# Two-layer block: latent attention, gated recurrence, convolution, gated merge, feed-forward

A Trainium2 kernel in Tile, and a series of changes to it. Each change is traced through the code, then its result is given.

Each of two layers normalises `xT`, runs dense projections, and mixes three branches before an output projection and a feed-forward part. A dense projection fetches fp32 weights, `piece` splits them into `whi` on ScalarE and `wlo` on VectorE, and `mm3` accumulates three matmuls in a PSUM tile. The list `dense` orders head tiles, gate tiles and merge tiles. After each entry the four generators in `streams` advance at their own start and rate, and `needs` drains a branch before the first merge that multiplies it. Tile orders all accesses and gives out slots, among them seven of tag "u" in `t4` (left-out lines give that tag also to `ybhi`, `yblo`, `ychi`, `yclo` and both `mix["sum"]` tiles, and give merges 0 to 7 PSUM tiles of tag "acc" and the later merges tiles of tag "hx"), two each for the PSUM tags "acc", "mx" and "hx", and fifteen for "gate".

## The inputs

The reference program's inputs, by name, type and shape:

~~~text
x: float32 [1, 256, 1024]
meta: float32 [16, 1024]
norm1_g: float32 [2, 1024]
w_in: float32 [2, 1024, 6560]
conv_w: float32 [2, 31, 512]
conv_b: float32 [2, 512]
conv_ln_g: float32 [2, 512]
conv_ln_b: float32 [2, 512]
w_conv_out: float32 [2, 512, 1024]
q_a_norm_g: float32 [2, 256]
w_uq: float32 [2, 256, 768]
kv_a_norm_g: float32 [2, 128]
w_ukv: float32 [2, 128, 1024]
q_norm_g: float32 [2, 96]
k_norm_g: float32 [2, 96]
w_attn_out: float32 [2, 512, 1024]
hgrn_lb_logits: float32 [2, 512]
hgrn_norm_g: float32 [2, 512]
w_hgrn_out: float32 [2, 512, 1024]
w_out: float32 [2, 1024, 1024]
norm2_g: float32 [2, 1024]
w_ff1: float32 [2, 1024, 4096]
w_ff2: float32 [2, 4096, 1024]
~~~

## The kernel

This version passes the check below. Parts that the changes do not touch are left out, as marked.

~~~python
from contextlib import ExitStack, contextmanager
import numpy as np
import concourse.bass as bass
import concourse.tile as tile
from concourse import mybir
from concourse._compat import with_exitstack
from concourse.masks import make_identity
F32 = mybir.dt.float32
F32R = mybir.dt.float32r
BF16 = mybir.dt.bfloat16
U8 = mybir.dt.uint8
AF = mybir.ActivationFunctionType
ALU = mybir.AluOpType
AX = mybir.AxisListType
P = 128
D = 1024
SEQ = 256
NM = 16
L = SEQ + NM
DEPTH = 2
EPS = 1e-6
CLAMP = 1.0 - 1e-6
KD = D // P
CT = 4
CK = 31
NH = 8
NOPE = 64
ROPE = 32
QK = NOPE + ROPE
VD = 64
HH = 4
FF = 4 * D
KF = FF // P
AHEAD = 500
LAG, INTO = 3, 4
NGATE = 15
NLAT = 8
BRANCHES = (1, 2, 0)
ORDER = "cffiiggccc"
WIN = (0, NM, NM + P)
WROWS = (NM, P, P)
N_HEAD_TILES = 28
C_CONV, C_CQ, C_CKV, C_KR = 0, 1024, 1280, 1408
C_HQ, C_HF, C_HI, C_HG, C_GATE = 1440, 1952, 2464, 2976, 3488
def win_tiles():
    t = [("kr", 0, C_KR, ROPE), ("kv", 0, C_CKV, P)]
    t += [("cq", j, C_CQ + P * j, P) for j in range(2)]
    t += [("q", h, C_HQ + P * h, P) for h in range(HH)]
    groups = {"c": [[("gt", c, C_CONV + 512 + P * c, P), ("a", c, C_CONV + P * c, P)] for c in range(CT)]}
    for kind, c0 in (("f", C_HF), ("i", C_HI), ("g", C_HG)):
        groups[kind] = [[(kind, h, c0 + P * h, P) for h in (h0, h0 + 1)] for h0 in (0, 2)]
    for kind in ORDER:
        t += groups[kind].pop(0)
    for b in BRANCHES:
        t += [("gate", (b, m), C_GATE + D * b + P * m, P) for m in range(KD)]
    return t
PP = {}
# ... lines 58 to 62 left out
NPP = _n
NHALF = PP["n1g"][0]
CC = {}
# ... lines 66 to 70 left out
NCC = _n
@with_exitstack
def block_kernel(ctx, tc, xT_d, pp_d, cc_d, win_d, wuq_d, wukv_d, wbr_d, wout_d, wff1_d, wff2_d, out_d):
    nc = tc.nc
    pe, act, dve, pool = nc.tensor, nc.scalar, nc.vector, nc.gpsimd
    MUL, ADD, SUB = ALU.mult, ALU.add, ALU.subtract
    const = ctx.enter_context(tc.tile_pool(name="const", bufs=1))
    resid = ctx.enter_context(tc.tile_pool(name="resid", bufs=1))
    wsp = ctx.enter_context(tc.tile_pool(name="wsp", bufs=3))
    actp = ctx.enter_context(tc.tile_pool(name="actp", bufs=2))
    small = ctx.enter_context(tc.tile_pool(name="small", bufs=4))
    ps_acc = ctx.enter_context(tc.tile_pool(name="ps_acc", bufs=2, space=bass.MemoryType.PSUM))
    ps_mx = ctx.enter_context(tc.tile_pool(name="ps_mx", bufs=2, space=bass.MemoryType.PSUM))
    ps_hx = ctx.enter_context(tc.tile_pool(name="ps_hx", bufs=2, space=bass.MemoryType.PSUM))
    ps_pt = ctx.enter_context(tc.tile_pool(name="ps_pt", bufs=1, space=bass.MemoryType.PSUM))
    ps_sm = ctx.enter_context(tc.tile_pool(name="ps_sm", bufs=1, space=bass.MemoryType.PSUM))
    def fetch(src, n=1024):
        raw = wsp.tile([P, 1024], F32, name="wraw", tag="wraw")
        nc.sync.dma_start(out=raw[:, :n], in_=src[:, :n])
        return raw
    xT = resid.tile([P, KD, L], F32, name="xT")
    pp = const.tile([P, DEPTH, NPP], F32, name="pp")
    with tc.high_priority(offset=2 * AHEAD):
        nc.scalar.dma_start(out=pp, in_=pp_d)
        for j in range(4):
# ... lines 96 to 98 left out
    pph = const.tile([P, DEPTH, NHALF], F32, name="pph")
    dve.tensor_scalar(out=pph, in0=pp[:, :, :NHALF], scalar1=0.5, scalar2=None, op0=MUL)
    ident = const.tile([P, P], F32, name="ident")
    make_identity(nc, ident)
    ident4 = const.tile([P, ROPE], F32, name="ident4")
    for b in range(4):
        pool.tensor_copy(out=ident4[ROPE * b:ROPE * (b + 1), :], in_=ident[ROPE * b:ROPE * (b + 1), ROPE * b:ROPE * (b + 1)])
    ones = const.tile([P, P], F32, name="ones")
    pool.memset(ones, 1.0)
    pickl = const.tile([P, 2], F32, name="pickl")
# ... lines 109 to 112 left out
    selc = const.tile([P, 32], F32, name="selc")
    pool.memset(selc, 0.0)
    pool.memset(selc[:, 0:1], 1.0 / 512.0)
    mhalf = const.tile([P, 24], F32, name="mhalf")
    pool.memset(mhalf, -0.5)
    omean = const.tile([P, 1], F32, name="omean")
    pool.memset(omean, 1.0 / D)
    sel96 = const.tile([P, 2, 32], F32, name="sel96")
# ... lines 121 to 123 left out
    d0 = const.tile([P, L], F32, name="d0")
# ... lines 125 to 127 left out
    hpad = const.tile([P, CT, CK - 1 + L], F32, name="hpad")
    pool.memset(hpad[:, :, 0:CK - 1], 0.0)
    cs = const.tile([P, L], F32, name="cs")
    rope = const.tile([P, 2, 3, ROPE], F32, name="rope")
    own = const.tile([P, NH], F32, name="own")
    dve.reduce_sum(out=own, in_=ident.rearrange("p (h k) -> p h k", h=NH), axis=AX.X)
    spread8 = const.tile([NM, P], F32, name="spread8")
    pool.tensor_copy(out=spread8.rearrange("p (h k) -> p h k", h=NH), in_=ident[:NM, :NM].unsqueeze(1).broadcast_to([NM, NH, NM]))
    identb = const.tile([P, P], BF16, name="identb")
    causal = const.tile([P, P], BF16, name="causal")
    causal2 = const.tile([P, 2 * (NM + P)], BF16, name="causal2")
    pool.memset(causal2, 0.0)
    zeros = const.tile([P, P], BF16, name="zeros")
    pool.memset(zeros, 0.0)
    masks = const.tile([P, 5 * P], U8, name="masks")
    def load_constants(unit):
        nc.scalar.dma_start(out=cs, in_=cc_d[:, CC["cs"][0]:CC["cs"][0] + L])
        nc.scalar.dma_start(out=rope, in_=cc_d[:, CC["tc"][0]:CC["tc"][0] + 6 * ROPE])
        o = CC["causal"][0]
        stage = unit("stage").rearrange("p h t -> p (h t)")
        nc.scalar.dma_start(out=stage[:, :6 * P], in_=cc_d[:, o:o + 6 * P])
        pool.tensor_copy(out=causal, in_=stage[:, :P])
        for j in range(2):
            o = j * (NM + P) + NM
            pool.tensor_copy(out=causal2[:, o:o + P], in_=stage[:, :P])
        pool.tensor_copy(out=masks, in_=stage[:, P:6 * P])
        pool.tensor_copy(out=identb, in_=ident)
    mask_b = masks[:, 0:2 * P].rearrange("p (h t) -> p h t", h=2)
    mask_l = {8 << j: masks[:, (2 + j) * P:(3 + j) * P] for j in range(3)}
    def par(l, name, j=0, n=1):
        o = PP[name][0] + j
        return pp[:, l, o:o + n]
    def hpar(l, name, j=0, n=1):
        o = PP[name][0] + j
        return pph[:, l, o:o + n]
    def psum_acc():
        return ps_acc.tile([P, 512], F32, name="acc", tag="acc")
    def psum_mx():
        return ps_mx.tile([P, 512], F32, name="mx", tag="mx")
    def psum_hx():
        return ps_hx.tile([P, 512], F32, name="hx", tag="hx")
    def psum_pt():
        return ps_pt.tile([P, 512], F32, name="pt", tag="pt")
    def psum_sm():
        return ps_sm.tile([P, 512], F32, name="sm", tag="sm")
    newest, dense_mms, begun = {}, [], []
    def piece(src, raw=None):
        with tc.high_priority(offset=AHEAD):
            raw = raw or fetch(src)
            hi = wsp.tile([P, 1024], F32R, name="whi", tag="whi", bufs=4)
            cast = act.copy(out=hi, in_=raw)
            begun.append(len(dense_mms))
            if len(begun) > LAG:
                tc.add_manual_dep(cast.ins, dense_mms[begun[-1 - LAG] + INTO].name,
                                  mybir.DependencyInfo(mybir.DependencyClass.NoSync, mybir.DependencyReason.DATA), reason="lead")
            lo = wsp.tile([P, 1024], F32R, name="wlo", tag="wlo", bufs=4)
            newest["lo"] = dve.tensor_tensor(out=lo, in0=raw, in1=hi.bitcast(F32), op=SUB).ins
        return hi, lo
    def split(hi, lo, src):
        act.copy(out=hi, in_=src)
        dve.tensor_tensor(out=lo, in0=src, in1=hi.bitcast(F32), op=SUB)
    def mm3(out, whi, wlo, xhi, xlo, start, stop):
        dense_mms.append(pe.matmul(out, whi, xhi, start=start, stop=False).ins)
        pe.matmul(out, wlo, xhi, start=False, stop=False)
        pe.matmul(out, whi, xlo, start=False, stop=stop)
    @contextmanager
    def together():
        traced = nc.cur_bb.bb.instructions
        last = traced[-1]
        yield
        start = next(k for k in reversed(range(len(traced))) if traced[k] is last) + 1
        mms = [i for i in traced[start:] if i.engine == last_pe]
        for a, b in zip(mms, mms[1:]):
            tc.add_manual_dep(b, a.name, mybir.DependencyInfo(mybir.DependencyClass.NoSync, mybir.DependencyReason.DATA),
                              reason="together")
    last_pe = mybir.EngineType.PE
    def rsqrt(out, src, n):
        pool.tensor_tensor(out=out, in0=src, in1=mhalf[:out.shape[0], :n], op=ALU.pow)
    def spread_rows(r, dst, wins, t0):
        n = len(wins)
        dg = small.tile([P, 3, P], F32, name="dg", tag="dg", bufs=1)
        dve.tensor_tensor(
            out=dg[:, :n, :], in0=ident.unsqueeze(1).broadcast_to([P, n, P]),
            in1=r.unsqueeze(2).broadcast_to([P, n, P]), op=MUL)
        with together():
            for j, (w, a, b) in enumerate(wins):
                pe.matmul(dst[:, a - t0:b - t0], ones, dg[:, j, a - w:b - w], start=True, stop=True)
    WALL = ((0, 0, 128), (NM, 128, 144), (NM + P, 144, 272))
    def rms_spread(sq, wcol, wins, t0, rtile=None):
        sm = psum_sm()
        n = len(wins)
        with together():
            for j, (w, _, _) in enumerate(wins):
                pe.matmul(sm[:, j:j + 1], sq[:, w:w + P], wcol, start=True, stop=True)
        me = small.tile([P, 4], F32, name="me", tag="me")
        dve.tensor_scalar(out=me[:, :n], in0=sm[:, :n], scalar1=EPS, scalar2=None, op0=ADD)
        r = rtile if rtile is not None else small.tile([P, 4], F32, name="r", tag="r")
# ... lines 225 to 228 left out
    ssum = resid.tile([P, L], F32, name="ssum")
    wkr = resid.tile([P, KD, ROPE], F32, name="wkr")
    def add_square(dst, x, k):
        if k == 0:
            act.activation(out=dst, in_=x, func=AF.Square)
        else:
            n = x.shape[1]
            q = small.tile([P, L], F32, name="sqx", tag="sqx", bufs=1)
            act.activation(out=q[:, :n], in_=x, func=AF.Square)
            dve.tensor_tensor(out=dst, in0=dst, in1=q[:, :n], op=ADD)
    def scaled_input(l):
        return (actp.tile([P, KD, L], F32R, name="xghi", tag="ahi"), actp.tile([P, KD, L], F32R, name="xglo", tag="alo"))
    def scale_input(xg, l, k):
        ins = act.activation(out=xg[0][:, k, :], in_=xT[:, k, :], func=AF.Copy, scale=par(l, "n1g", k))
        dve.scalar_tensor_tensor(out=xg[1][:, k, :], in0=xT[:, k, :], scalar=par(l, "n1g", k),
                                 in1=xg[0][:, k, :].bitcast(F32), op0=MUL, op1=SUB)
        return ins
    lb = const.tile([P, 8, HH], F32, name="lb")
    z0, z1 = par(0, "lbz", 0, HH), par(1, "lbz", 0, HH)
# ... lines 248 to 258 left out
    for l in range(DEPTH):
        last = l == DEPTH - 1
        T0 = NM if last else 0
        N = L - T0
        qtiles = (1, 2) if last else (0, 1, 2)
        if l == 0:
            xg = scaled_input(0)
# ... lines 266 to 269 left out
        hhi = actp.tile([P, KD, L], F32R, name="hhi", tag="ahi")
        hlo = actp.tile([P, KD, L], F32R, name="hlo", tag="alo")
        r1 = small.tile([P, 4], F32, name="r1", tag="r1", bufs=1)
        rb = rms_spread(ssum, omean, WALL, 0, rtile=r1)
        def normed(k):
            h32 = row("h32", "mr", 2)
            dve.scalar_tensor_tensor(out=h32, in0=xT[:, k, :], scalar=par(l, "n1g", k), in1=rb[:, :L], op0=MUL, op1=MUL)
            split(hhi[:, k, :], hlo[:, k, :], h32)
        mixer = tc.tile_pool(name=f"mixer{l}", bufs=1)
        mp = mixer.__enter__()
        t4p = tc.tile_pool(name=f"t4_{l}", bufs=7)
        t4 = t4p.__enter__()
        gpool = tc.tile_pool(name=f"gates{l}", bufs=NGATE)
        gp = gpool.__enter__()
        m2pool = tc.tile_pool(name=f"m2_{l}", bufs=1)
        m2p = m2pool.__enter__()
        rowpool = tc.tile_pool(name=f"row_{l}", bufs=1)
        rowp = rowpool.__enter__()
        def unit(name, dt=F32):
            return t4.tile([P, HH, L], dt, name=name, tag="u")
        hwpool = tc.tile_pool(name=f"hw_{l}", bufs=3)
        hwp = hwpool.__enter__()
        def pair(name):
            return hwp.tile([P, 2, L], F32, name=name, tag="hw")
        def half(name, tag, bufs):
            return m2p.tile([P, 512], F32, name=name, tag=tag, bufs=bufs)
        def row(name, tag, bufs):
            return rowp.tile([P, L], F32, name=name, tag=tag, bufs=bufs)
        rows = lambda w: (NM if w == 0 else P)
        for k in range(KD):
            normed(k)
        if l == 0:
            with tc.issue_after(scaled.ins):
                load_constants(unit)
        by_head = lambda t: t.rearrange("p (h t) -> p h t", h=HH)
        tiles = win_tiles()
        def win_acc(j, n0):
            hi, lo = piece(win_d[l, j], first["kv"] if l == 0 and j == 1 else None)
            xh, xl = xg if j < NLAT else (hhi, hlo)
            ps = psum_hx() if j < NLAT and j % 2 == 0 else psum_acc()
            for k in range(KD):
                o = k * P
                mm3(ps[:, :L - n0], hi[:, o:o + P], lo[:, o:o + P], xh[:, k, n0:], xl[:, k, n0:],
                    k == 0, k == KD - 1)
            return ps
# ... lines 315 to 322 left out
        def rope_keys(j):
            with tc.high_priority(offset=AHEAD):
                raw = first["kr"] if l == 0 else fetch(win_d[l, j], KD * ROPE)
                by_term = raw[:, :KD * ROPE].rearrange("p (k j) -> p k j", k=KD)
                dve.tensor_tensor(out=wkr, in0=by_term, in1=par(l, "n1g", 0, KD).unsqueeze(2).broadcast_to([P, KD, ROPE]), op=MUL)
            ps = psum_hx()
            for k in range(KD):
                b = k % 4 * ROPE
                pe.matmul(ps[b:b + ROPE, :L], wkr[:, k, :], xT[:, k, :], start=(k < 4), stop=(k >= 4))
            act.copy(out=krT, in_=ps[:, :L])
        def head_tile(j):
            kind, i, _, _ = tiles[j]
            if kind == "kr":
                rope_keys(j)
                return
            n0 = T0 if kind in ("q", "g") else 0
            ps = win_acc(j, n0)[:, :L - n0]
            with tc.high_priority(offset=200):
                take(kind, i, ps, n0)
# ... lines 342 to 373 left out
        scr = [actp.tile([P, 2, HH, L], F32, name=f"scr{t}", tag=t) for t in ("ahi", "alo")]
# ... lines 375 to 377 left out
        def latent_steps():
# ... lines 379 to 391 left out
            ra = mp.tile([P, 4, 6], F32, name="ra")
# ... lines 393 to 400 left out
            kr = mp.tile([P, 4, 3, ROPE], F32, name="kr")
            krr = mp.tile([P, 3, 2, ROPE], F32, name="krr")
            dve.tensor_tensor(out=kr[:, 0], in0=sm[:, 32:32 + 3 * ROPE].rearrange("p (w j) -> p w j", w=3),
                              in1=r1[:, 0:3].unsqueeze(2).broadcast_to([P, 3, ROPE]), op=MUL)
            krs = mp.tile([P, 2, 3], F32, name="krs")
# ... lines 406 to 440 left out
            rq = mp.tile([P, 2, 3, NH], F32, name="rq")
# ... lines 442 to 453 left out
            kvm = m2p.tile([P, 2, NH, NM], F32R, name="kvm", tag="k", bufs=3)
# ... lines 455 to 458 left out
            rcs = small.tile([P, 1], F32, name="rcs", tag="rcs")
            dve.tensor_copy(out=rcs, in_=rcm[:, 0:1])
            mla.update(qT=qT, kT=kT, vv=vv, rq=rq)
            for w in range(3):
# ... lines 463 to 481 left out
                ks = small.tile([P, 4, NH], F32, name="ks", tag="ks")
# ... lines 483 to 501 left out
        def attention_steps():
# ... lines 503 to 508 left out
            def finish(w, po):
                r = rows(w)
                split(ybhi[:, :, WIN[w]:WIN[w] + r], yblo[:, :, WIN[w]:WIN[w] + r], po[:, :, :r])
            maxs = {w: small.tile([P, 4, NH], F32, name="mxs", tag="mxs") for w in qtiles}
            metas = {w: small.tile([P, NH, NM], F32, name="pm", tag="pm", bufs=2) for w in (1, 2)}
# ... lines 514 to 546 left out
            def scores(w, hs):
                nk, n = WIN[w] + P, len(hs)
                s = psum_mx()
                out = [s[:, j * nk:(j + 1) * nk] for j in range(n)]
                if n == 2:
                    pe.matmul(s[:, :2 * nk], identb, causal2, start=True, stop=False)
                for j, (h, sh) in enumerate(zip(hs, out)):
                    pe.matmul(sh, qT[h // 4][:, h % 4, WIN[w]:WIN[w] + P], kT[h // 4][:, h % 4, :nk],
                              start=(n == 1), stop=(j == 1))
                if n == 1:
                    pe.matmul(out[0][:, nk - P:], identb, causal, start=False, stop=True)
                return out
            def weights(w, hs, out):
                nk, mx, sl = WIN[w] + P, maxs[w], slice(hs[0], hs[-1] + 1)
                for h, sh in zip(hs, out):
                    dve.reduce_max(out=mx[:, 0, h:h + 1], in_=sh, axis=AX.X)
                dve.scalar_tensor_tensor(out=mx[:, 1, sl], in0=mx[:, 0, sl], scalar=-1.0, in1=rq[:, 1, w, sl], op0=MUL, op1=MUL)
                ps = []
                for h, sh in zip(hs, out):
                    pr = row("pr", "pr", 4)[:, :nk]
                    with tc.issue_after(sig["ln"].ins):
                        act.activation(out=pr, in_=sh, func=AF.Exp, scale=rq[:, 1, w, h:h + 1],
                                       bias=mx[:, 1, h:h + 1], accum_out=mx[:, 2, h:h + 1])
                    ps.append(pr)
                dve.reciprocal(out=mx[:, 3, sl], in_=mx[:, 2, sl])
                for h, pr in zip(hs, ps):
# ... lines 573 to 576 left out
            def turn(w, hs, ps):
                c = hs[0] // 2
                pt = state["pt"] if w == 2 and hs[0] % 2 else psum_pt()
                state["pt"] = pt
                by_key = pt[:, :2 * w * P].rearrange("p (h w t) -> p h w t", h=2, w=w)
# ... lines 582 to 589 left out
            def turned(w, c, pt, a, b):
                if (w, c) not in pts_of:
                    pts_of[w, c] = half("pts", "at", 2)
                act.copy(out=pts_of[w, c][:, a:b], in_=pt[:, a:b])
            def values(w, c):
                pts = pts_of[w, c]
                if c is None:
                    return meta_values(w, pts)
                if c == 0:
                    po_of[w] = by_pair(psum_sm())
                    pe.matmul(po_of[w], zeros, causal.unsqueeze(1).broadcast_to([P, NH // 2, P]), start=True, stop=False)
                by_key = pts[:, :2 * w * P].rearrange("p (h w t) -> p h w t", h=2, w=w)
                for kw in range(w):
                    for j in (0, 1):
                        h = 2 * c + j
                        pe.matmul(place(po_of[w], h, P), vv[kw + 1][:, h * VD:(h + 1) * VD], by_key[:, j, kw, :],
                                  start=False, stop=False)
                if w == 1 and c == NH // 2 - 1:
                    meta_values(w, pts[:, 2 * P:3 * P])
            def meta_values(w, ptm):
                for c in range(NH // 2):
                    pe.matmul(po_of[w][:, c, :], vv[0][:, c * P:(c + 1) * P], ptm[:, :P], start=False, stop=(c == NH // 2 - 1))
                state["whole"] = w
            units = [(1, (2 * c, 2 * c + 1)) for c in range(NH // 2)] + [(2, (h,)) for h in range(NH)]
            nu = len(units)
            ready, due = {}, []
            for i in range(-2, nu + 2):
                yield
                now = scored = None
                with together():
                    if 0 <= i < nu:
                        now = turn(*units[i], ready.pop(i))
# ... lines 622 to 639 left out
        def hgrn_steps():
# ... lines 641 to 644 left out
            for hp in range(2):
                lf = pair("lf")
                lff = lf.rearrange("p h t -> p (h t)")
                dve.tensor_scalar(out=lf, in0=kk[:, 2 * hp:2 * hp + 2, :], scalar1=CLAMP, scalar2=None, op0=ALU.min)
                with tc.issue_after(sig["f"].ins):
                    sig["ln"] = act.activation(out=lff, in_=lff, func=AF.Ln, scale=-1.0, bias=1.0)
                for h in range(2):
# ... lines 652 to 654 left out
            for w in (1, 2):
                pool.memset(at[w], 0.0)
            own32 = lambda h: slice(ROPE * h, ROPE * h + NM)
            at[0] = mp.tile([P, NM], F32, name="at0")
            atm = mp.tile([P, SEQ], F32, name="atm")
# ... lines 660 to 664 left out
            et = small.tile([P, 6, HH], F32, name="et", tag="et", bufs=1)
            for hp in range(2):
                hs2 = slice(2 * hp, 2 * hp + 2)
                kk2, qq2, bb2 = kk[:, hs2, :], qq[:, hs2, :], bb[:, hs2, :]
                blk = lambda t, n: flat2(t).rearrange("p (b n) -> p b n", n=n)
                dd, ep, en = pair("dd"), pair("ep"), pair("en")
                b8 = blk(bb2, 8)
                dve.tensor_tensor(out=blk(dd, 8), in0=b8, in1=b8[:, :, 3:4].broadcast_to([P, 68, 8]), op=SUB)
                act.activation(out=flat2(ep), in_=flat2(dd), func=AF.Exp)
                act.activation(out=flat2(en), in_=flat2(dd), func=AF.Exp, scale=-1.0)
                dve.tensor_tensor(out=flat2(ep), in0=flat2(qq2), in1=flat2(ep), op=MUL)
                dve.tensor_tensor(out=flat2(en), in0=flat2(kk2), in1=flat2(en), op=MUL)
                ps = psum_hx().rearrange("p (w h t) -> p w h t", w=2, h=2)
                for w in (1, 2):
                    for h in range(2):
                        pe.matmul(ps[:, w - 1, h, :], en[:, h, WIN[w]:WIN[w] + P], ep[:, h, WIN[w]:WIN[w] + P],
                                  start=True, stop=True)
                for w in (1, 2):
                    dve.copy_predicated(out=at[w][:, hs2, :], mask=mask_b, data=ps[:, w - 1, :, :])
                if not last:
                    ps0 = psum_hx()
                    for h in range(2):
                        o = own32(2 * hp + h)
                        pe.matmul(ps0[o, :NM], en[:, h, :NM], ep[:, h, :NM], start=True, stop=True)
                    for h in range(2):
                        o = own32(2 * hp + h)
                        dve.copy_predicated(out=at[0][o, :], mask=mask_b[o, 0, o], data=ps0[o, :NM])
                yield
                for hs in (8, 16, 32):
                    o = 0 if hs == 8 else NM
                    nb = (L - o) // (2 * hs)
                    vb = lambda t: t[:, :, o:].rearrange("p h (b n) -> p h b n", n=2 * hs)
                    dl, ql, kl = pair("dl"), pair("ql"), pair("kl")
                    pool.memset(kl, 0.0)
                    dve.tensor_tensor(out=vb(dl), in0=vb(bb2), in1=vb(bb2)[:, :, :, hs - 1:hs].broadcast_to([P, 2, nb, 2 * hs]), op=SUB)
                    act.activation(out=vb(dl)[:, :, :, hs:], in_=vb(dl)[:, :, :, hs:], func=AF.Exp)
                    act.activation(out=vb(dl)[:, :, :, :hs], in_=vb(dl)[:, :, :, :hs], func=AF.Exp, scale=-1.0)
                    qlc = ql[:, :, :nb * hs].rearrange("p h (b n) -> p h b n", n=hs)
                    dve.tensor_tensor(out=qlc, in0=vb(qq2)[:, :, :, hs:], in1=vb(dl)[:, :, :, hs:], op=MUL)
                    dve.tensor_tensor(out=vb(kl)[:, :, :, :hs], in0=vb(kk2)[:, :, :, :hs], in1=vb(dl)[:, :, :, :hs], op=MUL)
                    ps = psum_hx()[:, :256].rearrange("p (w h t) -> p w h t", w=2, h=2)
                    for w in (1, 2):
                        q0 = (WIN[w] - o) // 2
                        for h in range(2):
                            pe.matmul(ps[:, w - 1, h, :], kl[:, h, WIN[w]:WIN[w] + P], ql[:, h, q0:q0 + 64],
                                      start=True, stop=True)
                    for w in (1, 2):
                        dve.copy_predicated(
                            out=flat2(at[w][:, hs2, :]).rearrange("p (b n) -> p b n", n=2 * hs)[:, :, hs:],
                            mask=mask_l[hs].rearrange("p (b n) -> p b n", n=hs),
                            data=flat2(ps[:, w - 1, :, :]).rearrange("p (b n) -> p b n", n=hs))
                    if hs == 8 and not last:
                        ps0 = psum_hx()
                        for h in range(2):
                            pe.matmul(ps0[own32(2 * hp + h), :8], kl[:, h, 0:NM], ql[:, h, 0:8], start=True, stop=True)
                        for h in range(2):
                            o = own32(2 * hp + h)
                            dve.copy_predicated(out=at[0][o, 8:16], mask=mask_l[8][o, o.start // 2:o.start // 2 + 8],
# ... lines 723 to 738 left out
                for w in (1, 2):
                    for h in range(2):
                        pe.matmul(ps[:64, w - 1, h, :], k1[:, h, WIN[w]:WIN[w] + 64], q1[:, h, WIN[w] + 64:WIN[w] + P],
                                  start=True, stop=True)
                for w in (1, 2):
                    act.copy(out=at[w][:64, hs2, 64:], in_=ps[:64, w - 1, :, :])
                yield
                qm = pair("qm")
# ... lines 747 to 751 left out
                ps = psum_hx()
                with together():
                    for h in range(2):
                        pe.matmul(ps[own32(2 * hp + h), :SEQ], k1[:, h, :NM], qm[:, h, NM:], start=True, stop=True)
                for h in range(2):
                    o = own32(2 * hp + h)
                    act.copy(out=atm[o, :], in_=ps[o, :SEQ])
                dve.tensor_tensor(out=k1[:, :, 16:80], in0=k1[:, :, 16:80], in1=bc(2), op=MUL)
                dve.tensor_tensor(out=q1[:, :, 208:272], in0=q1[:, :, 208:272], in1=bc(3), op=MUL)
                ps = psum_hx()[:, :256].rearrange("p (h t) -> p h t", h=2)
                for h in range(2):
                    pe.matmul(ps[:, h, :], k1[:, h, 16:144], q1[:, h, 144:272], start=True, stop=True)
                act.copy(out=atx[:, hs2, :], in_=ps)
                yield
            yield after("i", HH - 1)
            vtok = {w: half(f"vtok{w}", "h", 6) for w in (1, 2)}
            pss = [psum_hx(), psum_hx(), psum_mx()]
            with together():
                for w in (1, 2):
                    for h in range(HH):
                        pe.transpose(pss[w - 1][:, h * P:(h + 1) * P], vt[:, h, WIN[w]:WIN[w] + P], ident)
                for h in range(HH):
                    pe.matmul(pss[2][own32(h), :P], vt[:, h, :NM], ident, start=True, stop=True)
            for w in (1, 2):
                act.activation(out=vtok[w], in_=pss[w - 1], func=AF.Copy, scale=0.5)
# ... lines 777 to 779 left out
            rp = small.tile([P, 4], F32, name="rp", tag="rp", bufs=1)
# ... lines 781 to 784 left out
            for w in qtiles:
                r = rows(w)
                ps = psum_hx()
                with together():
                    if w == 0:
                        pe.matmul(ps[:r], at[0], vmeta, start=True, stop=True)
                    else:
                        pe.matmul(ps, atm[:, WIN[w] - NM:WIN[w] - NM + P], vmeta, start=True, stop=False)
                        for h in range(HH):
                            hc = slice(h * P, (h + 1) * P)
                            pe.matmul(ps[:, hc], at[w][:, h, :], vtok[w][:, hc], start=False, stop=(w == 1 and h == HH - 1))
                        for h in range(HH if w == 2 else 0):
                            hc = slice(h * P, (h + 1) * P)
                            pe.matmul(ps[:, hc], atx[:, h, :], vtok[1][:, hc], start=False, stop=(h == HH - 1))
                yield after("g", HH - 1)
                on = half("on", "k", 3)
                ss = small.tile([P, 3, HH], F32, name="ss", tag="ss")
# ... lines 802 to 812 left out
                yt = by_head(half("yt", "k", 3))
                dve.tensor_tensor(out=yt[:, :, :r], in0=pt[:, :, :r], in1=sgt[:, :, WIN[w]:WIN[w] + r], op=MUL)
                split(ychi[:, :, WIN[w]:WIN[w] + r], yclo[:, :, WIN[w]:WIN[w] + r], yt[:, :, :r])
                yield
        def conv_steps():
            acc = mp.tile([P, CT, L], F32, name="cacc")
            for c in range(CT):
                yield after("a", c)
                a = acc[:, c, :N]
                dve.tensor_scalar(out=a, in0=hpad[:, c, T0:T0 + N], scalar1=hpar(l, "cw", c * CK), scalar2=par(l, "cb", c),
                                  op0=MUL, op1=ADD)
                yield
                for k in range(1, CK):
                    with tc.issue_after(newest["lo"]):
                        dve.scalar_tensor_tensor(out=a, in0=hpad[:, c, T0 + k:T0 + k + N], scalar=hpar(l, "cw", c * CK + k), in1=a,
                                                 op0=MUL, op1=ADD)
                    yield
            def channel_mean(src):
                part = psum_mx()
                with together():
                    for c in (3, 2, 1, 0):
                        pe.matmul(part[32 * c:32 * c + 32, :N], selc, src[:, c, :N], start=True, stop=True)
                t = row("cmean", "mr", 2)
                act.copy(out=t[:, :N], in_=part[:, :N])
                return t
            over = lambda t: t.unsqueeze(1).broadcast_to([P, CT, N])
            mean = channel_mean(acc)
            pm = psum_mx()[:, :N]
            pe.matmul(pm, ones, mean[:, :N], start=True, stop=True)
            csq = unit("csq")
            dve.tensor_tensor(out=acc[:, :, :N], in0=acc[:, :, :N], in1=over(pm), op=SUB)
            act.activation(out=csq[:, :, :N], in_=acc[:, :, :N], func=AF.Square)
            yield
            cw = ((0, 0, 128), (128, 128, 256)) if last else WALL
            rb = rms_spread(channel_mean(csq), ones[:, 0:1], cw, 0)
            dve.tensor_tensor(out=acc[:, :, :N], in0=acc[:, :, :N], in1=over(rb[:, :N]), op=MUL)
            csg2 = unit("csg2")
            yahi = unit("yahi", F32R)
            yalo = unit("yalo", F32R)
            ys[0] = (yahi, yalo)
            yield
            for c in range(CT):
                act.activation(out=csg2[:, c, :N], in_=acc[:, c, :N], func=AF.Tanh, scale=hpar(l, "clg", c), bias=hpar(l, "clb", c))
                dve.tensor_scalar(out=acc[:, c, :N], in0=acc[:, c, :N], scalar1=hpar(l, "clg", c), scalar2=hpar(l, "clb", c),
                                  op0=MUL, op1=ADD)
                dve.scalar_tensor_tensor(out=acc[:, c, :N], in0=csg2[:, c, :N], scalar=1.0, in1=acc[:, c, :N], op0=ADD, op1=MUL)
                split(yahi[:, c, T0:], yalo[:, c, T0:], acc[:, c, :N])
                yield
        gates = {}
        mix = {}
        def gate_tile(i):
            ps = win_acc(N_HEAD_TILES + i, T0)
            gates[i] = gp.tile([P, L], F32, name="gate", tag="gate")
            act.activation(out=gates[i][:, :N], in_=ps[:, :N], func=AF.Tanh, scale=0.5)
        def merge_tile(i):
# ... lines 868 to 878 left out
            g, total = gates[i], mix["sum"][m // 4][:, m % 4, :N]
            with tc.high_priority(offset=AHEAD):
                dve.scalar_tensor_tensor(out=total if b == 0 else g[:, :N], in0=g[:, :N], scalar=1.0, in1=ps[:, :N], op0=ADD, op1=MUL)
            if b > 0:
                dve.tensor_tensor(out=total, in0=total, in1=g[:, :N], op=ADD)
            if b == 2:
                if m == 0:
                    mix["hi"] = actp.tile([P, KD, L], F32R, name="mhi", tag="ahi")
                    mix["lo"] = actp.tile([P, KD, L], F32R, name="mlo", tag="alo")
                act.activation(out=mix["hi"][:, m, T0:], in_=total, func=AF.Copy, scale=0.5)
                dve.scalar_tensor_tensor(out=mix["lo"][:, m, T0:], in0=total, scalar=0.5, in1=mix["hi"][:, m, T0:].bitcast(F32),
                                         op0=MUL, op1=SUB)
        dense = [(head_tile, j) for j in range(NLAT, N_HEAD_TILES)] + [(gate_tile, i) for i in range(NGATE)]
        for i in range(3 * KD):
            dense.append((merge_tile, i))
            if i + NGATE < 3 * KD:
                dense.append((gate_tile, i + NGATE))
        head_index = {(t[0], t[1]): j - NLAT for j, t in enumerate(tiles)}
        after = lambda kind, i: head_index[kind, i]
        streams = [(latent_steps(), (2, 1)[l], 250), (hgrn_steps(), (5, 4)[l], (60, 50)[l]),
                   (attention_steps(), (12, 8)[l], (250, 300)[l]), (conv_steps(), 4, 330)]
        done, held = [0] * len(streams), [0] * len(streams)
        needs = {0: 2, KD: 1, 2 * KD: 3}
        for t, (part, i) in enumerate(dense):
            if part is merge_tile and i in needs:
                for _ in streams[needs[i]][0]:
                    pass
            part(i)
            for n, (steps, start, rate) in enumerate(streams):
                while t >= max(start, held[n]) and done[n] < (t - start + 1) * rate // 100:
                    with tc.high_priority(offset=(400, 300, 400, 0)[n]):
                        held[n] = next(steps, None) or 0
                    done[n] += 1
        mhi, mlo = mix["hi"], mix["lo"]
        hwpool.__exit__(None, None, None)
        rowpool.__exit__(None, None, None)
# ... lines 915 to 918 left out
        ffn = tc.tile_pool(name=f"ffn{l}", bufs=1)
        fp = ffn.__enter__()
        xhi = actp.tile([P, KD, L], F32R, name="xhi", tag="ahi")
        xlo = actp.tile([P, KD, L], F32R, name="xlo", tag="alo")
        for c in range(4):
            for s in range(2):
                m = 2 * c + s
                ohi, olo = piece(wout_d[l, m])
                ps = psum_acc() if m % 2 == 0 else psum_hx()
                for k in range(KD):
                    o = k * P
                    mm3(ps[:, :N], ohi[:, o:o + P], olo[:, o:o + P], mhi[:, k, T0:], mlo[:, k, T0:], k == 0, k == KD - 1)
                xm = xT[:, m, T0:]
                dve.tensor_tensor(out=xm, in0=xm, in1=ps[:, :N], op=ADD)
                act.activation(out=xhi[:, m, T0:], in_=xm, func=AF.Copy, scale=par(l, "n2g", m))
                dve.scalar_tensor_tensor(out=xlo[:, m, T0:], in0=xm, scalar=par(l, "n2g", m), in1=xhi[:, m, T0:].bitcast(F32),
                                         op0=MUL, op1=SUB)
                add_square(ssum[:, T0:], xm, m)
        rb2 = psum_mx()
        pe.matmul(rb2[:, :N], ones, ssum[:, T0:], start=True, stop=True)
        r2 = fp.tile([P, L], F32, name="r2")
        dve.tensor_scalar(out=r2[:, :N], in0=rb2[:, :N], scalar1=1.0 / D, scalar2=EPS, op0=MUL, op1=ADD)
        dve.reciprocal(out=r2[:, :N], in_=r2[:, :N])
        fhi = fp.tile([P, KF, L], F32R, name="fhi")
        flo = fp.tile([P, KF, L], F32R, name="flo")
        for c in range(KF // 2):
            for s in range(2):
                m = 2 * c + s
                ahi, alo = piece(wff1_d[l, m])
                ps = psum_acc() if m % 2 == 0 else psum_hx()
                for k in range(KD):
                    o = k * P
                    mm3(ps[:, :N], ahi[:, o:o + P], alo[:, o:o + P], xhi[:, k, T0:], xlo[:, k, T0:], k == 0, k == KD - 1)
                rl = fp.tile([P, L], F32, name="rl", tag="rl", bufs=3)
                act.activation(out=rl[:, :N], in_=ps[:, :N], func=AF.Relu)
# ... lines 954 to 956 left out
        for m in range(KD):
            ps = psum_acc() if m % 2 == 0 else psum_hx()
            for k in range(KF):
                if k % 8 == 0:
# ... lines 961 to 963 left out
            t = fp.tile([P, L], F32, name="t", tag="rl", bufs=3)
            dve.tensor_tensor(out=t[:, :N], in0=ps[:, :N], in1=r2[:, :N], op=MUL)
            dve.tensor_tensor(out=xT[:, m, T0:], in0=xT[:, m, T0:], in1=t[:, :N], op=ADD)
            if last:
                nc.scalar.dma_start(out=out_d[:, m, :], in_=xT[:, m, NM:])
            else:
                if m == 0:
                    xg = scaled_input(l + 1)
# ... lines 972 to 974 left out
def _constants():
# ... lines 976 to 988 left out
    for w in range(3):
        rows = slice(WIN[w], WIN[w] + P)
        o = CC["tc"][0] + w * ROPE
        c[:, o:o + half], c[:, o + half:o + ROPE] = cos[rows], cos[rows]
# ... lines 993 to 997 left out
    c[:, CC["mb"][0]:CC["mb"][0] + 2 * P] = np.tile(base, (1, 2))
    for hs in (8, 16, 32):
# ... lines 1000 to 1002 left out
        c[:, o:o + P] = np.tile(m, (1, 2))
    return c
def _pack(w, kt, cols):
    lead = w.shape[:-2]
    n = len(lead)
    c = w.shape[-1] // cols
    a = w.reshape(lead + (kt, P, c, cols))
    a = a.transpose(tuple(range(n)) + (n + 2, n + 1, n, n + 3))
    return np.ascontiguousarray(a.reshape(lead + (c, P, kt * cols)))
def _layout(i):
    a = {k: np.asarray(v) for k, v in i.items()}
# ... lines 1014 to 1016 left out
    def put(name, v):
        o, n = PP[name]
        pp[:, :, o:o + n] = v
# ... lines 1020 to 1053 left out
def kernel(**inputs):
# ... lines 1055 to 1059 left out
    for n, v in zip(names, _layout(inputs)):
        arrays[f"in_{n}_dram"] = v
        args.append(nc.dram_tensor(f"in_{n}_dram", v.shape, mybir.dt.from_np(v.dtype), kind="ExternalInput").ap())
    args.append(nc.dram_tensor("out_0_dram", (P, KD, SEQ), F32, kind="ExternalOutput").ap())
# ... lines 1064 to 1069 left out
~~~

## The check

Each version is built for the chip and then run in the instruction-level simulator with its race detector on. The run must end, and the outputs must be finite and agree with the reference within bounds. A version can fail by a data race (a PSUM bank conflict among them), a semaphore race, a deadlock, NaN or inf, wrong values, a read of memory that it has not written, or a refusal by the build. The simulator fills memory that was never written with NaN and refuses most reads of bytes that still belong to an earlier tile. Tile gives a tile its slot at its first write; tiles of one tag take their slots in the order in which the code first writes them, while other ready work may be reordered; a deadlock over slots is found when the kernel is built.

## Change 1, to the kernel above

This one passes the check and is taken as given; some later changes start from it.

~~~diff
--- before.py
+++ after.py
@@ -32,7 +32,6 @@
 FF = 4 * D
 KF = FF // P
 AHEAD = 500
-LAG, INTO = 3, 4
 NGATE = 15
 NLAT = 8
 BRANCHES = (1, 2, 0)
@@ -170,16 +169,12 @@
         return ps_pt.tile([P, 512], F32, name="pt", tag="pt")
     def psum_sm():
         return ps_sm.tile([P, 512], F32, name="sm", tag="sm")
-    newest, dense_mms, begun = {}, [], []
+    newest = {}
     def piece(src, raw=None):
         with tc.high_priority(offset=AHEAD):
             raw = raw or fetch(src)
             hi = wsp.tile([P, 1024], F32R, name="whi", tag="whi", bufs=4)
-            cast = act.copy(out=hi, in_=raw)
-            begun.append(len(dense_mms))
-            if len(begun) > LAG:
-                tc.add_manual_dep(cast.ins, dense_mms[begun[-1 - LAG] + INTO].name,
-                                  mybir.DependencyInfo(mybir.DependencyClass.NoSync, mybir.DependencyReason.DATA), reason="lead")
+            act.copy(out=hi, in_=raw)
             lo = wsp.tile([P, 1024], F32R, name="wlo", tag="wlo", bufs=4)
             newest["lo"] = dve.tensor_tensor(out=lo, in0=raw, in1=hi.bitcast(F32), op=SUB).ins
         return hi, lo
@@ -187,7 +182,7 @@
         act.copy(out=hi, in_=src)
         dve.tensor_tensor(out=lo, in0=src, in1=hi.bitcast(F32), op=SUB)
     def mm3(out, whi, wlo, xhi, xlo, start, stop):
-        dense_mms.append(pe.matmul(out, whi, xhi, start=start, stop=False).ins)
+        pe.matmul(out, whi, xhi, start=start, stop=False)
         pe.matmul(out, wlo, xhi, start=False, stop=False)
         pe.matmul(out, whi, xlo, start=False, stop=stop)
     @contextmanager
@@ -896,7 +891,7 @@
         head_index = {(t[0], t[1]): j - NLAT for j, t in enumerate(tiles)}
         after = lambda kind, i: head_index[kind, i]
         streams = [(latent_steps(), (2, 1)[l], 250), (hgrn_steps(), (5, 4)[l], (60, 50)[l]),
-                   (attention_steps(), (12, 8)[l], (250, 300)[l]), (conv_steps(), 4, 330)]
+                   (attention_steps(), (12, 8)[l], (250, 300)[l]), (conv_steps(), (4, 8)[l], (330, 250)[l])]
         done, held = [0] * len(streams), [0] * len(streams)
         needs = {0: 2, KD: 1, 2 * KD: 3}
         for t, (part, i) in enumerate(dense):
~~~

## Change 2, on top of change 1

~~~diff
--- before.py
+++ after.py
@@ -670,10 +670,12 @@
                 dve.tensor_tensor(out=flat2(ep), in0=flat2(qq2), in1=flat2(ep), op=MUL)
                 dve.tensor_tensor(out=flat2(en), in0=flat2(kk2), in1=flat2(en), op=MUL)
                 ps = psum_hx().rearrange("p (w h t) -> p w h t", w=2, h=2)
-                for w in (1, 2):
-                    for h in range(2):
-                        pe.matmul(ps[:, w - 1, h, :], en[:, h, WIN[w]:WIN[w] + P], ep[:, h, WIN[w]:WIN[w] + P],
-                                  start=True, stop=True)
+                with together():
+                    for w in (1, 2):
+                        for h in range(2):
+                            for g in range(4):
+                                o, t = slice(32 * g, 32 * g + 32), slice(WIN[w] + 32 * g, WIN[w] + 32 * g + 32)
+                                pe.matmul(ps[o, w - 1, h, o], en[:, h, t], ep[:, h, t], start=True, stop=True)
                 for w in (1, 2):
                     dve.copy_predicated(out=at[w][:, hs2, :], mask=mask_b, data=ps[:, w - 1, :, :])
                 if not last:
@@ -891,7 +893,7 @@
         head_index = {(t[0], t[1]): j - NLAT for j, t in enumerate(tiles)}
         after = lambda kind, i: head_index[kind, i]
         streams = [(latent_steps(), (2, 1)[l], 250), (hgrn_steps(), (5, 4)[l], (60, 50)[l]),
-                   (attention_steps(), (12, 8)[l], (250, 300)[l]), (conv_steps(), (4, 8)[l], (330, 250)[l])]
+                   (attention_steps(), (12, 8)[l], (250, 300)[l]), (conv_steps(), 4, 330)]
         done, held = [0] * len(streams), [0] * len(streams)
         needs = {0: 2, KD: 1, 2 * KD: 3}
         for t, (part, i) in enumerate(dense):
~~~

The change replaces each 128-by-128 intra-block score matmul in `hgrn_steps` with four 32-by-32 diagonal matmuls inside `together()`, and paces `conv_steps` alike in both layers. Two things are to be checked: whether every byte of `ps` that `copy_predicated` reads under `mask_b` has been written for this tile, and whether the tag "u" tiles' first-write order in the second layer lets every slot be released.

`psum_hx()` gives a [P, 512] tile from two slots, viewed as w, h and t. The new matmul for `g` writes `ps[o, w - 1, h, o]`, partitions and columns 32g to 32g + 31. Four groups fill 4 × 32 × 32 = 4096 of the 16384 elements of each (w, h) square, so a partition receives 32 of every 128 columns. `copy_predicated` takes `data=ps[:, w - 1, :, :]`, all 128 partitions and 256 columns. `mask_b` decides what is stored in `at[w]`, not what is read.

At the first `hp` the bytes off the diagonal still belong to the earlier `hx` tile of that slot, and the simulator refuses the read. On a chip they would be discarded: `ep` and `en` serve blocks of 8, which lie inside the 32-by-32 squares.

For tag "u", call 131 of `conv_steps` first writes `yahi` and `yalo`. (t - 3) * 330 // 100 reaches it at t = 43 in both layers, after merge 4 has written the second sum, so those slots are released. The unwritten part of `ps` decides.

Verdict: it reads memory that it has not written, or goes out of bounds.

Result: the version read memory that it had not written, or went out of bounds.

~~~text
RuntimeError: Attempt to read data for psum tensor hx_1163 (id: 45) accessed memory that's potentially conflicting with
  - hx_987 (line 167, id: 36)
~~~

## Change 3, on top of change 1

~~~diff
--- before.py
+++ after.py
@@ -891,7 +891,7 @@
         head_index = {(t[0], t[1]): j - NLAT for j, t in enumerate(tiles)}
         after = lambda kind, i: head_index[kind, i]
         streams = [(latent_steps(), (2, 1)[l], 250), (hgrn_steps(), (5, 4)[l], (60, 50)[l]),
-                   (attention_steps(), (12, 8)[l], (250, 300)[l]), (conv_steps(), (4, 8)[l], (330, 250)[l])]
+                   (attention_steps(), (12, 8)[l], (250, 300)[l]), (conv_steps(), 4, 330)]
         done, held = [0] * len(streams), [0] * len(streams)
         needs = {0: 2, KD: 1, 2 * KD: 3}
         for t, (part, i) in enumerate(dense):
~~~

The change gives `conv_steps` the same start of 4 and rate of 330 in both layers, where the second layer had 8 and 250. Two things are to be checked: whether the second layer's first-write order of the seven-slot tag "u" tiles lets every slot be released, and whether `psum_mx` tiles shared by `conv_steps` and `attention_steps` are released in the order they are requested.

`conv_steps` takes 32 calls per channel, 128 up to the last tap. Call 129 writes `csq`, and call 131 first writes `csg2`, `yahi` and `yalo`. (t - 3) * 330 // 100 is 128 at t = 42 and 132 at t = 43. Merge i falls at t = 35 + 2i up to i = 8, so merge 4 is entry 43 and `part(i)` traces it before the streams move. In the second layer, too, the second `mix["sum"]` tile is written first. With `ybhi`, `yblo`, `ychi`, `yclo` and the first sum that makes six of seven slots. `csq`, then `csg2`, uses the seventh, and `yahi` and `yalo` take over the slots of `ybhi` and `yblo` after merge 7, which reads nothing of the convolution. Every slot is released.

`ps_mx` has two slots. `needs` drains `attention_steps` before merge 0 at t = 35, while `conv_steps` first takes `psum_mx()` in call 129 at t = 43. Each `s` of `scores` is freed by its `Exp`, which waits on `sig["ln"]`, not on the convolution. `part` is freed by the copy into `cmean` and `pm` by the subtraction. None waits for a later tile of the tag.

Verdict: it passes the check.

Result: the version passed the check.

## Change 4, on top of change 3

~~~diff
--- before.py
+++ after.py
@@ -698,11 +698,15 @@
                     dve.tensor_tensor(out=qlc, in0=vb(qq2)[:, :, :, hs:], in1=vb(dl)[:, :, :, hs:], op=MUL)
                     dve.tensor_tensor(out=vb(kl)[:, :, :, :hs], in0=vb(kk2)[:, :, :, :hs], in1=vb(dl)[:, :, :, :hs], op=MUL)
                     ps = psum_hx()[:, :256].rearrange("p (w h t) -> p w h t", w=2, h=2)
-                    for w in (1, 2):
-                        q0 = (WIN[w] - o) // 2
-                        for h in range(2):
-                            pe.matmul(ps[:, w - 1, h, :], kl[:, h, WIN[w]:WIN[w] + P], ql[:, h, q0:q0 + 64],
-                                      start=True, stop=True)
+                    step, nq = (2, 32) if hs == 32 else (1, 16)
+                    with together():
+                        for w in (1, 2):
+                            q0 = (WIN[w] - o) // 2
+                            for h in range(2):
+                                for g in range(0, 4, step):
+                                    t, q = WIN[w] + 32 * g, 16 * g
+                                    pe.matmul(ps[32 * g:32 * g + 32, w - 1, h, q:q + nq], kl[:, h, t:t + 32],
+                                              ql[:, h, q0 + q:q0 + q + nq], start=True, stop=True)
                     for w in (1, 2):
                         dve.copy_predicated(
                             out=flat2(at[w][:, hs2, :]).rearrange("p (b n) -> p b n", n=2 * hs)[:, :, hs:],
~~~

The change splits each level's score matmuls in `hgrn_steps` into 32-row key groups that write only their own query columns of `ps`, skipping odd groups when `hs` is 32. Two things are to be checked: whether the groups cover every element that `mask_l[hs]` selects, and whether every byte of `ps` that `copy_predicated` reads has been written for this tile.

For `hs` 8 and 16 a group of 32 keys holds whole blocks of 2 * `hs`, and its 16 compacted queries sit at `q` = 16g. For `hs` 32 a block spans 64 tokens. Its 32 keys lie in group 0 or 2, and its 32 queries start at `q` = 0 or 32, so `nq` is 32. Odd groups hold keys that `pool.memset(kl, 0.0)` leaves at zero. Every key and query pair of a block is computed.

`ps` has 64 columns for each (w, h). At `hs` = 8 a partition receives only the 16 columns of its own group, 64 of the 256 in all. `copy_predicated` takes `data=flat2(ps[:, w - 1, :, :])`, all 128 columns on all 128 partitions. `mask_l[hs]` selects what is stored, after the read.

"hx" has two slots. With `ps0` taken in between, the `hs` = 8 tile gets the slot of the intra-block `ps`, and 48 of every 64 columns still belong to that tile. The loop meets `hs` = 8 first; at 32 the odd groups' partitions would stay wholly unwritten. A chip would discard the unselected values; the simulator refuses the read.

Verdict: it reads memory that it has not written, or goes out of bounds.

Result: the version read memory that it had not written, or went out of bounds.

~~~text
RuntimeError: Attempt to read data for psum tensor hx_1263 (id: 49) accessed memory that's potentially conflicting with
  - hx_1163 (line 167, id: 45)
~~~
